# A change to a kernel

A Trainium2 kernel in raw Bass. Each change is traced through the code before it is run; then its result is given, and at the end why.

## The inputs

From the reference program:

~~~python
D_MODEL = 1024
BATCH = 1
SEQ = 2048
DEPTH = 1
MEM_LEN = 256
MLA_HEADS = 8
QK_NOPE_DIM = 64
QK_ROPE_DIM = 32
V_HEAD_DIM = 64
Q_LORA_RANK = 256
KV_LORA_RANK = 128
ROPE_THETA = 10000.0
Q_BLOCK = 128
CONV_WIDTH = 512
CONV_KSIZE = 3
XATTN_HEADS = 4
XATTN_HEAD_DIM = 128
N_GROUPS = 8
EXPERTS_PER_GROUP = 8
N_EXPERTS = N_GROUPS * EXPERTS_PER_GROUP
TOP_K_IN_GROUP = 2
EXPERT_FF = 256
DISPATCH_BLOCK = 128
N_BRANCHES = 2
EPS = 1e-6
COL_CQ = Q_LORA_RANK
COL_CKV = COL_CQ + KV_LORA_RANK
COL_KROPE = COL_CKV + QK_ROPE_DIM
COL_CONV = COL_KROPE + 3 * CONV_WIDTH
IN_COLS = COL_CONV + N_BRANCHES * D_MODEL
kernel_name = "hybrid_mla_shortconv_gated_hmoe_block"
~~~

The reference program's inputs, by name, type and shape:

~~~text
x: float32 [1, 2048, 1024]
mem: float32 [1, 256, 1024]
positions: int32 [1, 2048]
g_mix: float32 [1, 1024]
w_in: float32 [1, 1024, 4000]
b_gate: float32 [1, 2048]
g_cq: float32 [1, 256]
w_uq: float32 [1, 256, 768]
g_ckv: float32 [1, 128]
w_ukv: float32 [1, 128, 1024]
conv_w: float32 [1, 3, 512]
w_branch_a: float32 [1, 512, 1024]
w_branch_b: float32 [1, 512, 1024]
w_out: float32 [1, 1024, 1024]
g_xattn: float32 [1, 1024]
g_mem: float32 [1, 1024]
w_q_mem: float32 [1, 1024, 512]
w_kv_mem: float32 [1, 1024, 1024]
w_o_mem: float32 [1, 512, 1024]
g_moe: float32 [1, 1024]
w_router_group: float32 [1, 1024, 8]
b_router_group: float32 [1, 8]
w_router_expert: float32 [1, 1024, 64]
b_router_expert: float32 [1, 64]
w_gate_up: float32 [1, 64, 1024, 512]
w_down: float32 [1, 64, 256, 1024]
g_final: float32 [1024]
~~~

## The kernel

This version passes the check below. Parts that the changes do not touch are left out, as marked.

~~~python
import math
from contextlib import ExitStack
import numpy as np
import concourse.bass as bass
from concourse import mybir
P = 128
D = 1024
KD = D // P
T = 2048
NT = T // P
CH = 512
CM = 256
NC_ = T // CH
TQ = CH // P
# ... lines 15 to 19 left out
XH, XD = 4, 128
G, EG = 8, 8
E = G * EG
FF = 256
OVF = T * 2 // P - 1
NB = E + OVF + 1
EPS = 1e-6
RAW = 4
# ... lines 28 to 36 left out
I32 = mybir.dt.int32
U32 = mybir.dt.uint32
AX = mybir.AxisListType.X
C_ID, C_INV, C_SGN, C_ONE, C_COL, C_ROW, C_END = 0, 128, 129, 130, 133, 261, 262
V_CONV, V_BG, V_CQ, V_CKV, V_GX, V_GM, V_END = 0, 12, 28, 30, 31, 39, 47
class Scope:
    def __init__(self, nc, ctx, tag):
        self.nc, self.ctx, self.tag = nc, ctx, tag
    def sb(self, name, shape, dt=F32):
        return self.ctx.enter_context(self.nc.sbuf_tensor(f"{self.tag}_{name}", shape, dt))
    def at(self, name, shape, dt, offset):
        return self.nc.alloc_sbuf_tensor_at(f"{self.tag}_{name}", shape, dt, offset=offset)
    def ps(self, name, shape, dt=F32):
        return self.ctx.enter_context(self.nc.psum_tensor(f"{self.tag}_{name}", shape, dt))
    def sem(self, name):
        return self.ctx.enter_context(self.nc.semaphore(f"{self.tag}_{name}"))
    def kept(self, name):
        return self.nc.alloc_semaphore(f"{self.tag}_{name}")
# ... lines 55 to 58 left out
        def _(pool):
            runs = []
            for n in used:
                if runs and runs[-1][1] == n:
                    runs[-1][1] = n + 1
                else:
                    runs.append([n, n + 1])
            for a, b in runs:
                pool.sem_clear(range(a, b))
# ... lines 68 to 77 left out
        s_ = Scope(nc, ctx, "fr")
        hh = [hh0, s_.sb("hh1", [P, KD, CH], F32R)]
        hl = [hl0, s_.sb("hl1", [P, KD, CH], F32R)]
        raw = s_.sb("raw", [P, 2, KD, P])
# ... lines 82 to 104 left out
        ones = s_.sb("ones", [P, P])
# ... lines 106 to 114 left out
        psL = [s_.ps(f"psL{i}", [P, CH]) for i in range(4)]
        x_in = [s_.sem(f"x_in{i}") for i in range(4)]
# ... lines 117 to 122 left out
        w_hi, w_lo, mm_done, evac, y_done, conv_step, angle_step, pos_in, sin_done, signed = (s_.sem(n) for n in (
            "w_hi", "w_lo", "mm", "evac", "y_done", "conv_step", "angle_step", "pos_in", "sin_done", "signed"))
        mem_out, lw_in, ones_set, squared, stat, rooted, inverted, normed, rope_mm, rotated, k_rot, r_done, unit_mm, taken, r_out = (s_.sem(n) for n in (
            "mem_out", "lw_in", "ones_set", "squared", "stat", "rooted", "inverted", "normed", "rope_mm", "rotated", "k_rot", "r_done", "unit_mm", "taken", "r_out"))
        ident = cst[:, C_ID:C_ID + P]
        spare = bcx[:].rearrange("p b r c -> p (b r c)")
# ... lines 129 to 140 left out
        block = ctx.enter_context(nc.Block())
# ... lines 142 to 452 left out
            def link(ins):
                done[0] += 1
                ins.then_inc(angle_step, 1)
                dve.wait_ge(angle_step, done[0])
# ... lines 457 to 564 left out
def attention(nc, cst, masks, qn_d, qr_d, kn_d, kr_d, v_d, o_d, l_d, wk_mem, wv_mem, memT, kmT, vm, kv_in, km_d, vm_d,
# ... lines 566 to 574 left out
        part = [(i, k) for i in range(4 * c, 4 * c + 4) for k in range(c + 1)]
# ... lines 576 to 581 left out
        at = {}
# ... lines 583 to 590 left out
    with ExitStack() as ctx:
        s_ = Scope(nc, ctx, "at")
# ... lines 593 to 606 left out
        mm_ = s_.sb("mm", [P, NT])
# ... lines 608 to 621 left out
        block = ctx.enter_context(nc.Block())
# ... lines 623 to 715 left out
            def products(h, s, u):
                c, j = cols[u]
                off = max(0, j - 4 * c) * P
                pe.wait_ge(lo[u % 2], NU // 2 * h + u // 2 + 1 + PR // 2)
                if j == 0:
                    pe.wait_ge(o_out, 4 * h + c + 1)
                out = psO[c % 2][0:VA, off:CH]
                last = j == 4 * c + 3
                r = u % PR
                nc.tensor.matmul(out, vh[:, s, j, :], ph[:, r, off:CH], start=(j == 0), stop=False)
                nc.tensor.matmul(out, vh[:, s, j, :], pl[:, r, off:CH], start=False, stop=False)
                nc.tensor.matmul(out, vl[:, s, j, :], ph[:, r, off:CH], start=False, stop=last).then_inc(pv, 1)
# ... lines 728 to 892 left out
        def _(pool):
            G_ = nc.gpsimd
# ... lines 895 to 923 left out
def mix(nc, cst, vec, o_d, l_d, conv_d, gates_d, x, w_out, x2_d, wb_raw, wa_raw, wo_lo, ar, lr, aT, mixer, wbp, wap, hh, hl, wqh, wql, w_q, x2_out, bank0):
    NM, NQ = T // CM, CM // P
    PARTS = 4 + 4 + KD
    with ExitStack() as ctx:
        s_ = Scope(nc, ctx, "mx")
# ... lines 929 to 942 left out
        w_hi, w_lo, cv_in, x_in = (s_.sem(n) for n in ("w_hi", "w_lo", "cv_in", "x_in"))
# ... lines 944 to 975 left out
        block = ctx.enter_context(nc.Block())
        @block.sync
        def _(sp):
            def rows(c):
# ... lines 980 to 1042 left out
        def _(pe):
# ... lines 1044 to 1092 left out
        def _(act):
# ... lines 1094 to 1156 left out
        def _(pool):
            G_ = nc.gpsimd
            def conv_low(c, n):
                pool.wait_ge(in_hi, n)
                G_.tensor_tensor(cT[:, 1], cv[:], cT[:, 0], ALU.subtract).then_inc(c_lo, 1)
            def inputs(c):
                conv_low(c, 2 * c + 1)
                pool.wait_ge(in_hi, 2 * c + 2)
                G_.tensor_tensor(aT[:, 1], ar[:], aT[:, 0], ALU.subtract).then_inc(a_lo, 1)
            pool.sem_inc(m_lo, 2)
            conv_low(0, 2)
            def chunk(c, more):
                for j in range(KD):
                    pool.wait_ge(m_hi, KD * c + j + 1)
                    G_.tensor_tensor(mT[:, 1, j, :], m2[:, j % 2, 0, :], mT[:, 0, j, :], ALU.subtract).then_inc(m_lo, 1)
                if more:
                    inputs(c + 1)
            chunks(pool, chunk)
        @block.vector
        def _(dve):
# ... lines 1177 to 1201 left out
            def split_out(i):
                for e, half in enumerate((1, 0)):
                    dve.wait_ge(t_hi, 2 * i + e + 1)
                    ins = V.tensor_tensor(hl[:, 4 * half:4 * half + 4, i * P:(i + 1) * P], turn_space(i, half), hh[:, 4 * half:4 * half + 4, i * P:(i + 1) * P], ALU.subtract)
# ... lines 1206 to 1248 left out
def cross_attention(nc, cst, vec, kmT, vm, km_d, vm_d, w_o, g_moe, w_r, b_r, lg, sel, pre, x2_d, x3_d, h_d, hh, hl, wqh, wql, held_at, x2_out):
    XS = 1.0 / math.sqrt(XD)
    NR = G + E
    with ExitStack() as ctx:
        s_ = Scope(nc, ctx, "xa")
# ... lines 1254 to 1286 left out
        pooled, lower_set, rank_mm, copied = (s_.sem(n) for n in ("pooled", "lower_set", "rank_mm", "copied"))
# ... lines 1288 to 1297 left out
        at = {e: n for n, e in enumerate(order)}
# ... lines 1299 to 1305 left out
        block = ctx.enter_context(nc.Block())
        @block.sync
        def _(sp):
# ... lines 1309 to 1358 left out
        def _(pe):
# ... lines 1360 to 1408 left out
            def values(c, h):
                if h >= 2:
                    pe.wait_ge(o_lo, XH * c + h - 1)
                elif c > 0:
                    pe.wait_ge(added, 8 * c + h - 1)
                for b in range(2):
                    mm = nc.tensor.matmul(psO[h % 2][:], vm[:, b, h * XD:(h + 1) * XD], pT[:, h, b, :], start=(b == 0), stop=(b == 1))
                mm.then_inc(o_mm, 1)
# ... lines 1417 to 1488 left out
        def _(act):
# ... lines 1490 to 1594 left out
        def _(dve):
# ... lines 1596 to 1612 left out
            def split_out(i):
                tile = slice(i % TQ * P, (i % TQ + 1) * P)
                for e, half in enumerate((1, 0)):
                    dve.wait_ge(a_hi, 2 * i + e + 1)
                    f = slice(4 * half, 4 * half + 4)
                    ins = V.tensor_tensor(hl[:, f, tile], tp[half][:], hh[:, f, tile], ALU.subtract)
# ... lines 1619 to 1662 left out
            def link(ins):
                n_[0] += 1
                ins.then_inc(selected, 1)
                dve.wait_ge(selected, n_[0])
# ... lines 1667 to 1743 left out
        def _(pool):
            G_ = nc.gpsimd
            n = [0]
            def link(ins):
                n[0] += 1
                ins.then_inc(pooled, 1)
                pool.wait_ge(pooled, n[0])
            asg, rank = sel["asg"], sel["rank"]
            pool.wait_ge(o_mm, XH * NC_)
            G_.memset(pre["ones"][:], 1.0).then_inc(lower_set, 1)
            G_.tensor_scalar(pre["lower"][:], cst[:, C_COL:C_COL + P], cst[:, C_ROW:C_ROW + 1], None, ALU.is_gt).then_inc(lower_set, 1)
            for a in range(2):
                link(G_.tensor_scalar(pre["low_value"][:, a:a + 1], cst[:, C_ROW:C_ROW + 1], 2.0, float(a), ALU.mult, ALU.add))
            link(G_.tensor_scalar(pre["high_value"][:], cst[:, C_COL:C_COL + NT], 2.0 * P, 2.0 * P, ALU.mult, ALU.add))
            pool.wait_ge(selected, selects(1))
            first = slice(0, 2 * TQ)
            for a in range(2):
                link(G_.tensor_scalar(pre["value_low"][:, a, first, :], asg[:, a, first, :], pre["low_value"][:, a:a + 1], None, ALU.mult))
                link(G_.tensor_tensor(pre["value_high"][:, a, first, :], asg[:, a, first, :], pre["high_value"][:, first].unsqueeze(2).broadcast_to([P, 2 * TQ, E]), ALU.mult))
            pool.wait_ge(copied, 1)
            choose_ranks(G_, link, cst, asg, rank, pre["counted"][:], pre["spare"][:], pre["row_of"], 0, 2 * TQ)
def selects(c):
    return 31 + 32 * c
def select(V, link, lg, sel, cst, c, part):
    tiles = slice(c * CH // P, (c + 1) * CH // P)
    S8, S4 = [P, CH // P, 8], [P, CH // P, G, EG]
    iota8 = cst[:, C_COL:C_COL + 8].unsqueeze(1).broadcast_to(S8)
    gm, ing, ohg, oh = sel["gm"][:, tiles, :], sel["ing"], sel["ohg"], sel["oh"]
    lg = lg[:, c % 2 * (CH // P):(c % 2 + 1) * (CH // P), :]
# ... lines 1773 to 1778 left out
    gl = lg[:, :, 0:G]
# ... lines 1780 to 1782 left out
        link(V.tensor_tensor(sel["pg"][:, tiles, :], gl, gm[:, :, 0:1].broadcast_to(S8), ALU.subtract))
# ... lines 1784 to 1796 left out
    if part in (5, 6):
        a = part - 5
        link(V.scalar_tensor_tensor(sel["expert"][:, a, tiles].unsqueeze(2), sel["ci"][:, 0], 8.0, sel["ci"][:, 1 + a], ALU.mult, ALU.add))
        link(V.tensor_tensor(sel["asg"][:, a, tiles, :].rearrange("p t (g e) -> p t g e", g=G), ohg[:].unsqueeze(3).broadcast_to(S4),
                             oh[:, a].unsqueeze(2).broadcast_to(S4), ALU.mult))
    if part == 7:
        link(V.tensor_tensor(sel["cp"][:, tiles, :], sel["asg"][:, 0, tiles, :], sel["asg"][:, 1, tiles, :], ALU.add))
# ... lines 1804 to 1951 stand in the diff
    if a > 0:
        mm = nc.tensor.matmul(out, ones[:], cp[:, a - 1:b - 1, :], start=False, stop=True)
    return mm
def choose_ranks(G_, link, cst, asg, rank, counted, spare, row_of, a, b):
    for e in range(2):
        link(G_.tensor_tensor(spare, asg[:, e, a:b, :], counted, ALU.mult))
        w = E // 2
        while w > 1:
            link(G_.tensor_tensor(spare[:, :, 0:w], spare[:, :, 0:w], spare[:, :, w:2 * w], ALU.add))
            w //= 2
        link(G_.tensor_tensor(rank[:, e, a:b].unsqueeze(2), spare[:, :, 0:1], spare[:, :, 1:2], ALU.add))
# ... lines 1963 to 1975 stand in the diff
        over_rows = s_.at("over_rows", [P, 2, NT, P], F32, gh_at + half)
        over_pick = s_.at("over_pick", [P, NT, E], F32, gh_at + 3 * half)
        over_of = s_.at("over_of", [P, 2, NT, NB - E], F32, gh_at + 3 * half + 4 * D)
        scan = s_.at("scan", [P, 3, E // 2 + E], F32, gh_at + 3 * half + 8 * D)
        over_int = s_.at("over_int", [P, E], I32, gh_at + 3 * half + 9 * D + 512)
        over_small = s_.at("over_small", [P, 4, 2, NT], F32, gh_at + 3 * half + 10 * D)
        over_block = s_.at("over_block", [P, 2, NT], I32, gh_at + 3 * half + 10 * D + 512)
# ... lines 1983 to 1992 stand in the diff
        psY = [s_.ps(f"psY{i}", [P, CH]) for i in range(2)]
        st = [s_.kept("st0"), s_.kept("st1")]
        iyd = s_.sem("iyd")
        h_hi, h_lo, d_hi, d_lo = (s_.sem(n) for n in ("h_hi", "h_lo", "d_hi", "d_lo"))
        ixd, turned, x_hi, x_lo, used, up, sig, gt, hid, hturn, hcopy, down, ya, yv = (s_.sem(n) for n in (
# ... lines 1998 to 2003 stand in the diff
            with eng.If(n_ovf > 0):
                prepare()
                with eng.Fori(0, OVF) as o:
# ... lines 2007 to 2019 left out
        def _(sp):
            def load(e, r, i):
                sp.dma_start(raw[:, r, i, :], w_exp[bass.ds(e, 1), i].rearrange("a p n -> p (a n)")).then_inc(r_in[r][i], 16)
            def gate_and_up(e, r):
                for i in range(2):
                    sp.wait_ge(w_lo, 2 * e + i + 1)
                    load(e + RAW, r, i)
# ... lines 2027 to 2032 stand in the diff
                for r in range(RAW):
                    gate_and_up(RAW * t + (r + 2), (r + 2) % RAW)
                    way_down(RAW * t + r, r)
# ... lines 2036 to 2039 left out
            for j in (0, 1, 3, 4, 2, 6, 7, 5):
                r, i = 1 + j // 3, j % 3
                e = E - RAW + r
                if i < 2:
                    sp.wait_ge(w_lo, 2 * e + i + 1)
                else:
                    sp.wait_ge(down, e + 1)
                sp.dma_start(raw[:, r, i, :].rearrange("p (t d) -> p t d", d=D),
                             x3_d[2 * j * P:2 * (j + 1) * P, :].rearrange("(t p) d -> p t d", p=P)).then_inc(x3_in[j], 16)
# ... lines 2049 to 2055 left out
        def _(pool):
            def gather(b, s):
                pool.wait_ge(turned, b - 1)
                nc.gpsimd.tensor_copy(ix[:, s:s + 1], rows[:, bass.ds(b, 1)]).then_inc(ixd, 1)
                pool.wait_ge(ixd, b - 1)
                nc.gpsimd.tensor_tensor(idle[:], idle[:], idle[:], ALU.add)
                nc.gpsimd.indirect_dma_start(xg[:, s, :], None, h_d, bass.IndirectOffsetOnAxis(ap=ix[:, s:s + 1].bitcast(U32), axis=0),
                                             bounds_check=T - 1, oob_is_err=False).then_inc(x_in[s], 16)
            def scatter(b, s):
                pool.wait_ge(ya, b + 2)
                pool.wait_ge(yv, b + 2)
                nc.gpsimd.tensor_copy(iy[:, s:s + 1], tab[:, bass.ds(b, 1)]).then_inc(iyd, 1)
                pool.wait_ge(iyd, b + 1)
# ... lines 2069 to 2076 stand in the diff
                for s in range(2):
                    gather(2 * t + s, s)
                    scatter(2 * t + (s - 4), s)
            for b in range(E - 4, E):
# ... lines 2081 to 2087 left out
        def _(pe):
            def turn(b, s, nx, first=False):
                pe.wait_ge(x_in[s], nx)
# ... lines 2091 to 2095 left out
            def gate_up(b, s, free=None):
                if free is not None:
                    pe.wait_ge(hid, free + 1)
                for i in range(2):
                    pe.wait_ge(x_lo, 2 * b + i + 1)
                    pe.wait_ge(w_lo, 2 * b + i + 1)
# ... lines 2102 to 2113 left out
            def go_down(b, s, r, nw):
                pe.wait_ge(r_in[r][2], nw)
# ... lines 2116 to 2120 left out
                pe.wait_ge(d_lo, b + 1)
                pe.wait_ge(ya, b + 1)
                for k in range(2):
                    lo = raw_lo[:, r, 2, k * D:k * D + CH]
# ... lines 2125 to 2130 stand in the diff
            def step(b, t, j, more, more2):
                s = j % 2
                gate_up(b, s, b - 1)
                turn_hidden(b - 1, 1 - s)
# ... lines 2135 to 2145 left out
            def overflow_table():
                pe.wait_ge(over_ready, 1)
                nc.tensor.matmul(psH[0:1, 0, 0:32], over_last[:], cst[0:32, C_ID:C_ID + 32], start=True, stop=True).then_inc(over_mm, 1)
# ... lines 2149 to 2155 left out
        def _(act):
            def weights_high(e, s, r, nw, free=None, parts=(0, 1)):
                for i in parts:
                    act.wait_ge(r_in[r][i], nw)
                    if free is not None:
                        act.wait_ge(used, 2 * free + i + 1)
                    nc.scalar.copy(gh[:, s, i], raw[:, r, i, :].rearrange("p (k n) -> p k n", k=KD // 2)).then_inc(w_hi, 1)
            def take_x(b, s, first=False):
                act.wait_ge(turned, b + 1)
                for i in range(2):
                    if not first:
                        act.wait_ge(used, 2 * b - 2)
                    nc.scalar.copy(xh[:, s, 4 * i:4 * i + 4, :], psX[i][:]).then_inc(x_hi, 1)
            def sigmoid(b, s):
                act.wait_ge(used, 2 * b + 2)
                nc.scalar.activation(sg[:, s, :], psG[s][:, 0:FF], ACT.Sigmoid).then_inc(sig, 1)
            def take_h(b):
# ... lines 2173 to 2175 left out
                nc.scalar.copy(hT[:], psH[:]).then_inc(hcopy, 1)
                nc.scalar.copy(hTh[:], psH[:]).then_inc(h_hi, 1)
            def down_high(b, r, nw):
                act.wait_ge(r_in[r][2], nw)
                if not isinstance(b, int) or b > 0:
                    act.wait_ge(down, b)
                nc.scalar.copy(dh[:], raw[:, r, 2, :].rearrange("p (k n) -> p k n", k=2)[:, :, 0:CH]).then_inc(d_hi, 1)
            def take_y(b, s, n):
                act.wait_ge(down, b + 1)
                if not isinstance(n, int) or n > 0:
# ... lines 2186 to 2191 stand in the diff
            weights_high(1, 1, 1, 16)
            sigmoid(0, 0)
            take_x(1, 1, True)
            weights_high(2, 0, 2, 16, 0, (0,))
            down_high(0, 0, 16)
            def step(b, t, j, more, more2):
# ... lines 2198 to 2225 left out
        def _(dve):
            V = nc.vector
            def weights_low(e, s, r, parts=(0, 1)):
                for i in parts:
                    dve.wait_ge(w_hi, 2 * e + i + 1)
                    V.tensor_tensor(gl[:, s, i], raw[:, r, i, :].rearrange("p (k n) -> p k n", k=KD // 2), gh[:, s, i], ALU.subtract).then_inc(w_lo, 1)
            def take_x(b, s):
                for i in range(2):
                    dve.wait_ge(x_hi, 2 * b + i + 1)
                    V.tensor_tensor(xl[:, s, 4 * i:4 * i + 4, :], psX[i][:], xh[:, s, 4 * i:4 * i + 4, :], ALU.subtract).then_inc(x_lo, 1)
            def hidden(b, s):
                dve.wait_ge(sig, b + 1)
                V.tensor_tensor(sg[:, s, :], psG[s][:, 0:FF], sg[:, s, :], ALU.mult).then_inc(gt, 1)
                dve.wait_ge(gt, b + 1)
                V.tensor_tensor(hm[:, s, :], psG[s][:, FF:], sg[:, s, :], ALU.mult).then_inc(hid, 1)
            def take_h(b):
                dve.wait_ge(h_hi, b + 1)
                V.tensor_tensor(hTl[:], psH[:], hTh[:], ALU.subtract).then_inc(h_lo, 1)
            def down_low(b, r):
# ... lines 2245 to 2250 stand in the diff
            weights_low(1, 1, 1)
            hidden(0, 0)
            take_x(1, 1)
            weights_low(2, 0, 2, (0,))
            down_low(0, 0)
            def step(b, t, j, more, more2):
# ... lines 2257 to 2274 left out
            def overflow_table():
                n = [0]
                def link(ins):
                    n[0] += 1
                    ins.then_inc(over_step, 1)
                    dve.wait_ge(over_step, n[0])
                expert, rank = sel["expert"], sel["rank"]
# ... lines 2282 to 2297 left out
                dve.sem_inc(over_ready, 1)
                small = lambda i: over_small[:, i]
                SE, SO, SR = [P, NT, E], [P, NT, NB - E], [P, NT // 2, P]
# ... lines 2301 to 2319 left out
                dve.sem_inc(over_ready, 1)
                dve.wait_ge(over_mm, 2)
                link(V.tensor_copy(meta[:, 0:32], psH[0:1, 0, 0:32]))
                table = psG[1][:, 0:NB - E]
# ... lines 2324 to 2326 left out
                dve.sem_inc(over_set, 1)
            overflow(dve, more, overflow_table)
def combine(nc, raw, x3_in, y_d, wts, g, out):
    R = 6
    with ExitStack() as ctx:
        s_ = Scope(nc, ctx, "cb")
# ... lines 2333 to 2343 left out
        block = ctx.enter_context(nc.Block())
# ... lines 2345 to 2347 left out
        def _(sp):
            def load(i):
                if i >= R:
                    sp.wait_ge(added, i - R + 1)
                sp.dma_start(ys[:, i % R].rearrange("p a d -> p (a d)"), y_rows[i]).then_inc(y_in[i % R], 16)
            def store(i):
                sp.wait_ge(done, i + 1)
                sp.dma_start(out[i * P:(i + 1) * P, :], yo[:, i % 3, :]).then_inc(stored[i % 3], 16)
            load(0)
            sp.dma_start(gb[:], g.broadcast_to([P, D])).then_inc(g_in, 16)
            for i in range(1, R):
                load(i)
            for i in range(NT):
                if i + R < NT:
                    load(i + R)
                store(i)
            for e in range(3):
                sp.wait_ge(stored[e], 16 * ((NT - e + 2) // 3))
        @block.vector
        def _(dve):
            V = nc.vector
            V.memset(eps[:], EPS).then_inc(eps_set, 1)
            def add(i):
                if i % 2 == 0:
                    dve.wait_ge(x3_in[i // 2], 16)
                dve.wait_ge(y_in[i % R], 16 * (i // R + 1))
                V.scalar_tensor_tensor(x_tile(i), ys[:, i % R, 0, :], wts[:, i, 0:1], x_tile(i), ALU.mult, ALU.add).then_inc(first_added, 1)
                dve.wait_ge(first_added, i + 1)
                V.scalar_tensor_tensor(x_tile(i), ys[:, i % R, 1, :], wts[:, i, 1:2], x_tile(i), ALU.mult, ALU.add).then_inc(added, 1)
            def norm(i):
                dve.wait_ge(rms_done, i + 1)
                V.reciprocal(st[:, i % 2, 2:3], st[:, i % 2, 1:2]).then_inc(rcp_done, 1)
                dve.wait_ge(rcp_done, i + 1)
                if i >= 3:
                    dve.wait_ge(stored[i % 3], 16 * (i // 3))
                if i == 0:
                    dve.wait_ge(g_in, 16)
                V.scalar_tensor_tensor(yo[:, i % 3, :], x_tile(i), st[:, i % 2, 2:3], gb[:], ALU.mult, ALU.mult).then_inc(done, 1)
            add(0)
            for i in range(NT):
                if i + 1 < NT:
                    add(i + 1)
                norm(i)
        @block.scalar
        def _(act):
            act.wait_ge(eps_set, 1)
            for i in range(NT):
                act.wait_ge(added, i + 1)
                if i >= 2:
                    act.wait_ge(rcp_done, i - 1)
                nc.scalar.activation(sq[:], x_tile(i), ACT.Square, accum_out=st[:, i % 2, 0:1]).then_inc(sq_done, 1)
                act.wait_ge(sq_done, i + 1)
                nc.scalar.activation(st[:, i % 2, 1:2], st[:, i % 2, 0:1], ACT.Sqrt, bias=eps[:], scale=1.0 / D).then_inc(rms_done, 1)
def program(nc, a, out):
    def scratch(name, shape, dt=F32):
# ... lines 2403 to 2409 left out
    x2_d, x3_d, h_d = scratch("x2_d", (T, D)), scratch("x3_d", (T, D)), scratch("h_d", (T, D))
    y_d = scratch("y_d", (2 * T, D))
    km_d, vm_d = scratch("km_d", (P, XH * MEM)), scratch("vm_d", (P, MEM // P * XH * XD))
    x = a["x"]
    with ExitStack() as outer:
        g_ = Scope(nc, outer, "all")
        cst = g_.sb("cst", [P, C_END])
# ... lines 2417 to 2424 left out
            e_.sb("both", [P, 2, KD, CH])
# ... lines 2426 to 2449 left out
        expert, rank = (g_.sb(n, [P, 2, NT]) for n in ("expert", "rank"))
        sel_at = -(-nc.sbuf_base // 32) * 32
        lg = g_.sb("lg", [P, 2 * TQ, G + E])
        sel = {n: g_.sb(n, shape, dt) for n, shape, dt in (
            ("gm", [P, NT, 5], F32), ("pg", [P, NT, G], F32), ("ci", [P, 3, TQ, 1], F32), ("ohg", [P, TQ, 8], F32),
            ("oh", [P, 2, TQ, 8], F32), ("ing", [P, TQ, 8], F32),
            ("asg", [P, 2, NT, E], BF16), ("cp", [P, NT, E], BF16))}
        sel["expert"], sel["rank"] = expert, rank
        back_at = -(-nc.sbuf_base // 32) * 32
        tab_at, rows_at, wts_at = back_at, back_at + 4 * 96, back_at + 8 * 96
# ... lines 2460 to 2466 stand in the diff
        with ExitStack() as mid:
            m_ = Scope(nc, mid, "mi")
            kmT = m_.sb("kmT", [P, XH, MEM])
            vm = m_.sb("vm", [P, MEM // P, XH * XD])
            cross_attention(nc, cst, vec, kmT, vm, km_d, vm_d, a["w_o_mem"], a["g_moe"], a["w_r"], a["b_r"], lg, sel, pre, x2_d, x3_d, h_d, hh, hl, wqh, wql, held_at, x2_out)
        clear_semaphores(nc)
        with ExitStack() as back:
            b_ = Scope(nc, back, "ba")
            assert nc.sbuf_base == back_at
            tab = b_.sb("tab", [P, 96], I32)
            rows = b_.sb("rows", [P, 96], I32)
            wts = b_.sb("wts", [P, NT, 2])
            meta = b_.sb("meta", [1, 40], I32)
            counts = b_.sb("counts", [P, E])
            raw_at = -(-nc.sbuf_base // 32) * 32
            raw = b_.sb("raw", [P, RAW, 3, 2 * D])
            raw_lo = b_.at("raw_lo", [P, RAW, 3, 2 * D], F32R, raw_at)
            r_in = [[b_.sem(f"r_in{r}_{i}") for i in range(3)] for r in range(RAW)]
            def load_first_experts(sp):
                for e in range(RAW):
                    for i in range(3):
                        sp.dma_start(raw[:, e, i, :], a["w_exp"][e, i]).then_inc(r_in[e][i], 16)
            xg = b_.sb("xg", [P, 2, D])
            x_in = [b_.sem("x_in0"), b_.sem("x_in1")]
            shared = back.enter_context(ExitStack())
            h_ = Scope(nc, shared, "sh")
            assert nc.sbuf_base == hole_at
            h_.sb("hole", [P, 4608])
# ... lines 2495 to 2504 stand in the diff
    c = np.zeros((P, C_END), np.float32)
    p = np.arange(P)
    c[:, C_ID:C_ID + P] = np.eye(P)
# ... lines 2508 to 2555 left out
~~~

## The check

Each version is built for the chip and then run in the instruction-level simulator with its race detector on. The run must end, and the outputs must be finite and agree with the reference within bounds. A version can fail by a data race, a semaphore race, a deadlock, NaN or inf, wrong values, a read of memory that it has not written, or a refusal by the build. The simulator fills memory that was never written with NaN and refuses most reads of bytes that still belong to an earlier tile. The race detector takes semaphore waits and drains, with what follows from them, as order. Queue order serves between TensorE's matmuls and transposes, except in the row-tile case below; on another engine it does not order a compute instruction's write after an earlier compute instruction's read, whatever the distance. It also counts as data races, when nothing orders them, two engines on one PSUM bank and 32-partition quadrant, reads included; two matmuls from different row tiles of one tiling mode into one bank and quadrant; and two Pool instructions in which different Q7 cores both read or both write the same 16 partitions, the cores being counted from each operand's start partition. A wait on an engine's compute instruction covers its earlier compute instructions. Most reads of SBUF or PSUM bytes last written under another tensor's name are refused, padding included.

## Change 1, to the kernel above

~~~diff
--- before.py
+++ after.py
@@ -1804,148 +1804,141 @@
         for i in range(c * CH // P, (c + 1) * CH // P):
             if i > 0:
                 link(V.tensor_tensor(sel["cp"][:, i, :], sel["cp"][:, i, :], sel["cp"][:, i - 1, :], ALU.add))
-def route(nc, cst, sel, wts, tab, rows, meta, counts, pre, h_d, xg, x_in, raw, r_in, gh, gl, w_hi, w_lo, lg, load_first_experts):
+def route(nc, s_, cst, sel, wts, tab, rows, meta, counts, pre, h_d, xg, x_in, raw, r_in, gh, gl, w_hi, w_lo, lg, load_first_experts,
+          big, cnti, extra, tf, ix, idle, psL, psT, psK, spare_ps):
     A, B = 2 * TQ, 3 * TQ
-    with ExitStack() as ctx:
-        s_ = Scope(nc, ctx, "rt")
-        big = s_.sb("big", [P, 2, TQ, E])
-        cnti = s_.sb("cnti", [P, E], I32)
-        extra = s_.sb("extra", [P, E + 1])
-        tf = s_.sb("tf", [P, E])
-        ix = s_.sb("ix", [P, 3], I32)
-        idle = s_.sb("idle", [1, 8])
-        psL = s_.ps("psL", [P, CH])
-        psT = s_.ps("psT", [P, CH])
-        psK = s_.ps("psK", [P, CH])
-        step_, pooled, ex, mm_k, ready, values_set, rows_one, table, rows_set, idle_set, warm, ixd = (s_.sem(n) for n in (
-            "step", "pooled", "ex", "mm_k", "ready", "values_set", "rows_one", "table", "rows_set", "idle_set", "warm", "ixd"))
-        last_one, copied = s_.sem("last_one"), s_.sem("copied")
-        group_ready, pair_ready = s_.sem("group_ready"), s_.sem("pair_ready")
-        gm, pg, asg, cp, rank = (sel[n] for n in ("gm", "pg", "asg", "cp", "rank"))
-        lower, ones, low_value, high_value, row_of, value_low, value_high, spare = (pre[n] for n in (
-            "lower", "ones", "low_value", "high_value", "row_of", "value_low", "value_high", "spare"))
-        L_ = psL[:].rearrange("p (t e) -> p t e", e=E)
-        block = ctx.enter_context(nc.Block())
-        @block.sync
-        def _(sp):
-            load_first_experts(sp)
-        @block.gpsimd
-        def _(pool):
-            G_ = nc.gpsimd
-            G_.memset(idle[:], 0.0).then_inc(idle_set, 1)
-            G_.tensor_copy(ix[:, 2:3], cst[:, C_ONE + 1:C_ONE + 2]).then_inc(idle_set, 1)
-            pool.wait_ge(idle_set, 2)
-            G_.tensor_tensor(idle[:], idle[:], idle[:], ALU.add)
-            for s in range(2):
-                G_.indirect_dma_start(xg[:, s, :], None, h_d, bass.IndirectOffsetOnAxis(ap=ix[:, 2:3].bitcast(U32), axis=0),
-                                      bounds_check=T - 1, oob_is_err=False).then_inc(warm, 16)
-            n = [0]
-            def link(ins):
-                n[0] += 1
-                ins.then_inc(pooled, 1)
-                pool.wait_ge(pooled, n[0])
-            pool.wait_ge(copied, 1)
-            choose_ranks(G_, link, cst, asg, rank, spare[:, TQ:2 * TQ, :], spare[:, 0:TQ, :], row_of, A, B)
-            pool.sem_inc(rows_one, 1)
-            pool.wait_ge(warm, 32)
-            pool.wait_ge(rows_set, 1)
-            for b in range(2):
-                G_.tensor_copy(ix[:, b:b + 1], rows[:, b:b + 1]).then_inc(ixd, 1)
-                pool.wait_ge(ixd, b + 1)
-                G_.tensor_tensor(idle[:], idle[:], idle[:], ALU.add)
-                G_.indirect_dma_start(xg[:, b, :], None, h_d, bass.IndirectOffsetOnAxis(ap=ix[:, b:b + 1].bitcast(U32), axis=0),
-                                      bounds_check=T - 1, oob_is_err=False).then_inc(x_in[b], 16)
-        @block.tensor
-        def _(pe):
-            def products(a, i):
-                nc.tensor.matmul(psT[:, 0:E], row_of[:, a, i, :], value_low[:, a, i, :], start=(a == 0 and i == 0), stop=False)
-                return nc.tensor.matmul(psT[:, 0:E], row_of[:, a, i, :], value_high[:, a, i, :], start=False, stop=(a == 1 and i == NT - 1))
-            ranks(nc, psL[:, 0:TQ * E], lower, ones, asg, cp, A, B).then_inc(mm_k, 1)
-            for i in range(A):
-                for a in range(2):
-                    products(a, i)
-            pe.wait_ge(values_set, 1)
-            pe.wait_ge(rows_one, 1)
+    step_, ex, mm_k, asg_set, ready, values_set, chosen, columns, table, rows_set, idle_set, warm, rows_at = (s_.sem(n) for n in (
+        "step", "ex", "mm_k", "asg_set", "ready", "values_set", "chosen", "columns", "table", "rows_set", "rt_idle", "warm", "rows_at"))
+    last_one, squared = s_.sem("last_one"), s_.sem("squared")
+    group_ready, pair_ready = s_.sem("group_ready"), s_.sem("pair_ready")
+    gm, pg, asg, cp, rank = (sel[n] for n in ("gm", "pg", "asg", "cp", "rank"))
+    lower, ones, low_value, high_value, row_of, value_low, value_high, minus = (pre[n] for n in (
+        "lower", "ones", "low_value", "high_value", "row_of", "value_low", "value_high", "minus"))
+    L_ = psL.rearrange("p (t e) -> p t e", e=E)
+    def sync(sp):
+        load_first_experts(sp)
+    def gpsimd(pool):
+        G_ = nc.gpsimd
+        G_.memset(idle[:], 0.0).then_inc(idle_set, 1)
+        G_.tensor_copy(ix[:, 2:3], cst[:, C_ONE + 1:C_ONE + 2]).then_inc(idle_set, 1)
+        pool.wait_ge(idle_set, 2)
+        G_.tensor_tensor(idle[:], idle[:], idle[:], ALU.add)
+        for s in range(2):
+            G_.indirect_dma_start(xg[:, s, :], None, h_d, bass.IndirectOffsetOnAxis(ap=ix[:, 2:3].bitcast(U32), axis=0),
+                                  bounds_check=T - 1, oob_is_err=False).then_inc(warm, 16)
+        pool.wait_ge(warm, 32)
+        pool.wait_ge(rows_set, 1)
+        G_.tensor_copy(ix[:, 0:2], rows[:, 0:2]).then_inc(rows_at, 1)
+        pool.wait_ge(rows_at, 1)
+        G_.tensor_tensor(idle[:], idle[:], idle[:], ALU.add)
+        for b in range(2):
+            G_.indirect_dma_start(xg[:, b, :], None, h_d, bass.IndirectOffsetOnAxis(ap=ix[:, b:b + 1].bitcast(U32), axis=0),
+                                  bounds_check=T - 1, oob_is_err=False).then_inc(x_in[b], 16)
+        pool.sem_inc(rows_at, 1)
+    def tensor(pe):
+        def products(a, i):
+            nc.tensor.matmul(psT[:, 0:E], row_of[:, a, i, :], value_low[:, a, i, :], start=(a == 0 and i == 0), stop=False)
+            return nc.tensor.matmul(psT[:, 0:E], row_of[:, a, i, :], value_high[:, a, i, :], start=False, stop=(a == 1 and i == NT - 1))
+        ranks(nc, psL[:, 0:TQ * E], lower, ones, asg, cp, A, B).then_inc(mm_k, 1)
+        for i in range(A):
+            for a in range(2):
+                products(a, i)
+        out = psL[:, TQ * E:2 * TQ * E]
+        pe.wait_ge(asg_set, 1)
+        nc.tensor.matmul(out, lower[:], asg[:, 0, B:NT, :], start=True, stop=False)
+        nc.tensor.matmul(out, lower[:], asg[:, 1, B:NT, :], start=False, stop=False)
+        pe.wait_ge(ready, 1)
+        nc.tensor.matmul(out, ones[:], cp[:, B - 1:NT - 1, :], start=False, stop=True).then_inc(mm_k, 1)
+        nc.tensor.matmul(psK, ones[:], cp[:, NT - 1, :], start=True, stop=True).then_inc(mm_k, 1)
+        pe.wait_ge(values_set, 2)
+        pe.wait_ge(last_one, 1)
+        for i in range(B, NT):
+            products(0, i)
+        pe.wait_ge(columns, 1)
+        for a in range(2):
             for i in range(A, B):
-                for a in range(2):
-                    products(a, i)
-            pe.wait_ge(ready, 1)
-            ranks(nc, psL[:, TQ * E:2 * TQ * E], lower, ones, asg, cp, B, NT).then_inc(mm_k, 1)
-            nc.tensor.matmul(psK[:, 0:E], ones[:], cp[:, NT - 1, :], start=True, stop=True).then_inc(mm_k, 1)
-            pe.wait_ge(values_set, 2)
-            for a in range(2):
-                pe.wait_ge(last_one, a + 1)
-                for i in range(B, NT):
-                    mm = products(a, i)
-            mm.then_inc(table, 1)
-        @block.scalar
-        def _(act):
-            def values(a, b):
-                for e in range(2):
-                    nc.scalar.mul(value_low[:, e, a:b, :], asg[:, e, a:b, :], low_value[:, e:e + 1])
-                for i in range(a, b):
-                    ins = nc.scalar.mul(value_high[:, :, i, :], asg[:, :, i, :], 2.0 * P * (i + 1))
-                ins.then_inc(values_set, 1)
-            act.wait_ge(mm_k, 1)
-            nc.scalar.copy(spare[:, TQ:2 * TQ, :], L_[:, 0:TQ, :]).then_inc(copied, 1)
-            values(A, B)
-            act.wait_ge(group_ready, 1)
-            nc.scalar.activation(pg[:], pg[:], ACT.Exp).then_inc(ex, 1)
-            act.wait_ge(pair_ready, 1)
-            nc.scalar.activation(gm[:, :, 2:3], gm[:, :, 2:3], ACT.Exp).then_inc(ex, 1)
-            act.wait_ge(ready, 1)
-            values(B, NT)
-            for i in range(2):
-                act.wait_ge(r_in[0][i], 16)
-                nc.scalar.copy(gh[:, 0, i], raw[:, 0, i, :].rearrange("p (k n) -> p k n", k=KD // 2)).then_inc(w_hi, 1)
-        @block.vector
-        def _(dve):
-            V = nc.vector
-            n = [0]
-            def link(ins):
-                n[0] += 1
-                ins.then_inc(step_, 1)
-                dve.wait_ge(step_, n[0])
-            def weights_low(i):
-                dve.wait_ge(w_hi, i + 1)
-                V.tensor_tensor(gl[:, 0, i], raw[:, 0, i, :].rearrange("p (k n) -> p k n", k=KD // 2), gh[:, 0, i], ALU.subtract).then_inc(w_lo, 1)
-            last_chunk = NC_ - 1
-            select(V, link, lg, sel, cst, last_chunk, 0)
-            dve.sem_inc(group_ready, 1)
-            for part in range(1, 5):
-                select(V, link, lg, sel, cst, last_chunk, part)
-            dve.sem_inc(pair_ready, 1)
-            for part in range(5, 8):
-                select(V, link, lg, sel, cst, last_chunk, part)
-            dve.sem_inc(ready, 1)
-            dve.wait_ge(mm_k, 2)
-            S4 = [P, 2, TQ, E]
-            link(V.tensor_tensor(big[:], asg[:, :, B:NT, :], L_[:, TQ:2 * TQ, :].unsqueeze(1).broadcast_to(S4), ALU.mult))
-            link(V.tensor_reduce(rank[:, :, B:NT].unsqueeze(3), big[:], AX, ALU.add))
-            for a in range(2):
-                SR = [P, TQ, P]
-                V.tensor_tensor(row_of[:, a, B:NT, :], cst[:, C_COL:C_COL + P].unsqueeze(1).broadcast_to(SR),
-                                rank[:, a, B:NT].unsqueeze(2).broadcast_to(SR), ALU.is_equal).then_inc(last_one, 1)
-            dve.wait_ge(mm_k, 3)
-            link(V.tensor_copy(counts[:], psK[:, 0:E]))
-            dve.wait_ge(table, 1)
-            link(V.tensor_scalar(tf[:], psT[:, 0:E], 0.0, float((1 << 20) + 2 * P), ALU.is_equal, ALU.mult))
-            link(V.scalar_tensor_tensor(tab[:, 0:E], psT[:, 0:E], -2.0 * P, tf[:], ALU.add, ALU.add))
-            link(V.tensor_scalar(rows[:, 0:E], tab[:, 0:E], 1, None, ALU.arith_shift_right))
-            dve.sem_inc(rows_set, 1)
-            weights_low(0)
-            link(V.tensor_scalar(cnti[:], counts[:], 127.0, None, ALU.add))
-            link(V.tensor_scalar(cnti[:], cnti[:], 7, None, ALU.arith_shift_right))
-            link(V.tensor_scalar(extra[:, 0:E], cnti[:], 1.0, 0.0, ALU.subtract, ALU.max))
-            link(V.tensor_reduce(extra[:, E:E + 1], extra[:, 0:E], AX, ALU.add))
-            link(V.tensor_copy(meta[:, 32:33], extra[0:1, E:E + 1]))
-            dve.wait_ge(ex, 2)
-            link(V.tensor_reduce(gm[:, :, 3:4], pg[:], AX, ALU.add))
-            link(V.tensor_scalar(gm[:, :, 4:5], gm[:, :, 2:3], 1.0, None, ALU.add))
-            link(V.tensor_tensor(gm[:, :, 3:4], gm[:, :, 3:4], gm[:, :, 4:5], ALU.mult))
-            link(V.reciprocal(wts[:, :, 0:1], gm[:, :, 3:4]))
-            link(V.tensor_tensor(wts[:, :, 1:2], wts[:, :, 0:1], gm[:, :, 2:3], ALU.mult))
-            weights_low(1)
+                products(a, i)
+        pe.wait_ge(last_one, 2)
+        for i in range(B, NT):
+            mm = products(1, i)
+        mm.then_inc(table, 1)
+    def scalar(act):
+        def values(a, b):
+            for e in range(2):
+                nc.scalar.mul(value_low[:, e, a:b, :], asg[:, e, a:b, :], low_value[:, e:e + 1])
+            for i in range(a, b):
+                ins = nc.scalar.mul(value_high[:, :, i, :], asg[:, :, i, :], 2.0 * P * (i + 1))
+            ins.then_inc(values_set, 1)
+        values(A, B)
+        act.wait_ge(group_ready, 1)
+        nc.scalar.activation(pg[:], pg[:], ACT.Exp).then_inc(ex, 1)
+        act.wait_ge(pair_ready, 1)
+        nc.scalar.activation(gm[:, :, 2:3], gm[:, :, 2:3], ACT.Exp).then_inc(ex, 1)
+        act.wait_ge(asg_set, 1)
+        values(B, NT)
+        act.wait_ge(chosen, 1)
+        for e in range(2):
+            for i in range(A, B):
+                nc.scalar.activation(row_of[:, e, i, :], cst[:, C_COL:C_COL + P], ACT.Square, bias=minus[:, e, i - A:i - A + 1], scale=1.0).then_inc(squared, 1)
+        act.wait_ge(squared, 2 * TQ)
+        nc.scalar.activation(row_of[:, :, A:B, :], row_of[:, :, A:B, :], ACT.Relu, bias=1.0, scale=-1.0).then_inc(columns, 1)
+        for i in range(2):
+            act.wait_ge(r_in[0][i], 16)
+            nc.scalar.copy(gh[:, 0, i], raw[:, 0, i, :].rearrange("p (k n) -> p k n", k=KD // 2)).then_inc(w_hi, 1)
+    def vector(dve):
+        V = nc.vector
+        n = [0]
+        def link(ins):
+            n[0] += 1
+            ins.then_inc(step_, 1)
+            dve.wait_ge(step_, n[0])
+        last_chunk = NC_ - 1
+        select(V, link, lg, sel, cst, last_chunk, 0)
+        dve.sem_inc(group_ready, 1)
+        for part in range(1, 5):
+            select(V, link, lg, sel, cst, last_chunk, part)
+        dve.sem_inc(pair_ready, 1)
+        for part in range(5, 7):
+            select(V, link, lg, sel, cst, last_chunk, part)
+        dve.sem_inc(asg_set, 1)
+        select(V, link, lg, sel, cst, last_chunk, 7)
+        dve.sem_inc(ready, 1)
+        S4 = [P, 2, TQ, E]
+        dve.wait_ge(mm_k, 1)
+        link(V.tensor_tensor(big[:], asg[:, :, A:B, :], L_[:, 0:TQ, :].unsqueeze(1).broadcast_to(S4), ALU.mult))
+        link(V.tensor_reduce(rank[:, :, A:B].unsqueeze(3), big[:], AX, ALU.add))
+        link(V.tensor_scalar(minus[:], rank[:, :, A:B], -1.0, None, ALU.mult))
+        dve.sem_inc(chosen, 1)
+        dve.wait_ge(mm_k, 2)
+        link(V.tensor_tensor(big[:], asg[:, :, B:NT, :], L_[:, TQ:2 * TQ, :].unsqueeze(1).broadcast_to(S4), ALU.mult))
+        link(V.tensor_reduce(rank[:, :, B:NT].unsqueeze(3), big[:], AX, ALU.add))
+        for a in range(2):
+            SR = [P, TQ, P]
+            V.tensor_tensor(row_of[:, a, B:NT, :], cst[:, C_COL:C_COL + P].unsqueeze(1).broadcast_to(SR),
+                            rank[:, a, B:NT].unsqueeze(2).broadcast_to(SR), ALU.is_equal).then_inc(last_one, 1)
+        dve.wait_ge(mm_k, 3)
+        link(V.tensor_copy(counts[:], psK))
+        dve.wait_ge(table, 1)
+        link(V.tensor_scalar(tf, psT[:, 0:E], 0.0, float((1 << 20) + 2 * P), ALU.is_equal, ALU.mult))
+        link(V.scalar_tensor_tensor(tab[:, 0:E], psT[:, 0:E], -2.0 * P, tf, ALU.add, ALU.add))
+        link(V.tensor_scalar(rows[:, 0:E], tab[:, 0:E], 1, None, ALU.arith_shift_right))
+        dve.sem_inc(rows_set, 1)
+        link(V.tensor_scalar(cnti, counts[:], 127.0, None, ALU.add))
+        link(V.tensor_scalar(cnti, cnti, 7, None, ALU.arith_shift_right))
+        link(V.tensor_scalar(extra[:, 0:E], cnti, 1.0, 0.0, ALU.subtract, ALU.max))
+        link(V.tensor_reduce(extra[:, E:E + 1], extra[:, 0:E], AX, ALU.add))
+        link(V.tensor_copy(meta[:, 32:33], extra[0:1, E:E + 1]))
+        dve.wait_ge(ex, 2)
+        link(V.tensor_reduce(gm[:, :, 3:4], pg[:], AX, ALU.add))
+        link(V.tensor_scalar(gm[:, :, 4:5], gm[:, :, 2:3], 1.0, None, ALU.add))
+        link(V.tensor_tensor(gm[:, :, 3:4], gm[:, :, 3:4], gm[:, :, 4:5], ALU.mult))
+        link(V.reciprocal(wts[:, :, 0:1], gm[:, :, 3:4]))
+        link(V.tensor_tensor(wts[:, :, 1:2], wts[:, :, 0:1], gm[:, :, 2:3], ALU.mult))
+        dve.wait_ge(rows_at, 2)
+        for i in range(2):
+            dve.wait_ge(w_hi, i + 1)
+            V.tensor_tensor(gl[:, 0, i], raw[:, 0, i, :].rearrange("p (k n) -> p k n", k=KD // 2), gh[:, 0, i], ALU.subtract).then_inc(w_lo, 1)
+    return sync, gpsimd, tensor, scalar, vector
 def ranks(nc, out, lower, ones, asg, cp, a, b):
     nc.tensor.matmul(out, lower[:], asg[:, 0, a:b, :], start=True, stop=False)
     mm = nc.tensor.matmul(out, lower[:], asg[:, 1, a:b, :], start=False, stop=a == 0)
@@ -1963,13 +1956,13 @@
     for e in range(2):
         for i in range(a, b):
             link(G_.tensor_scalar(row_of[:, e, i, :], cst[:, C_COL:C_COL + P], rank[:, e, i:i + 1], None, ALU.is_equal))
-def experts(nc, cst, h_d, x3_d, w_exp, y_d, tab, rows, meta, raw, raw_lo, r_in, x3_in, xg, x_in, y, gh, gl, w_hi, w_lo, sel, counts, hole_at, gh_at):
+def experts(nc, cst, h_d, x3_d, w_exp, y_d, tab, rows, meta, raw, raw_lo, r_in, x3_in, xg, x_in, y, gh, gl, w_hi, w_lo, sel, counts, hole_at, gh_at,
+            wts, pre, lg, load_first_experts):
     with ExitStack() as ctx:
         s_ = Scope(nc, ctx, "ex")
-        ix = s_.sb("ix", [P, 2], I32)
+        ix = s_.sb("ix", [P, 3], I32)
         iy = s_.sb("iy", [P, 2], I32)
         idle = s_.sb("idle", [1, 8])
-        idle_set = s_.sem("idle_set")
         xh, xl = (s_.at(n, [P, 2, KD, P], F32R, hole_at + 8 * D * i) for i, n in enumerate(("xh", "xl")))
         sg = s_.at("sg", [P, 2, FF], F32, hole_at + 16 * D)
         half = 16 * D
@@ -1983,10 +1976,15 @@
         over_cmp = s_.at("over_cmp", [32, E], F32, gh_at + 3 * half + 11 * D)
         over_last = s_.at("over_last", [32, 1], F32, gh_at + 3 * half + 11 * D + 256)
         over_flag = s_.at("over_flag", [P, NB - E], F32, gh_at + 3 * half + 12 * D)
+        hm_at = -(-nc.sbuf_base // 32) * 32
         hm = s_.sb("hm", [P, 2, FF])
         hT = s_.sb("hT", [P, 2, P])
         hTh, hTl = (s_.sb(n, [P, 2, P], F32R) for n in ("hTh", "hTl"))
+        dh_at = -(-nc.sbuf_base // 32) * 32
         dh = s_.sb("dh", [P, 2, CH], F32R)
+        big = s_.at("big", [P, 2, TQ, E], F32, dh_at)
+        cnti, extra, tf = (s_.at(n, shape, dt, hm_at + at) for n, shape, dt, at in (
+            ("cnti", [P, E], I32, 0), ("extra", [P, E + 8], F32, 256), ("tf", [P, E], F32, 576)))
         psX = [s_.ps(f"psX{i}", [P, 4, P]) for i in range(2)]
         psG = [s_.ps(f"psG{i}", [P, 2 * FF]) for i in range(2)]
         psH = s_.ps("psH", [P, 2, P])
@@ -1998,6 +1996,8 @@
             "ixd", "turned", "x_hi", "x_lo", "used", "up", "sig", "gt", "hid", "hturn", "hcopy", "down", "ya", "yv"))
         over_step, over_ready, over_mm, over_set = (s_.sem(n) for n in ("over_step", "over_ready", "over_mm", "over_set"))
         ident = cst[:, C_ID:C_ID + P]
+        first = route(nc, s_, cst, sel, wts, tab, rows, meta, counts, pre, h_d, xg, x_in, raw, r_in, gh, gl, w_hi, w_lo, lg, load_first_experts,
+                      big, cnti[:], extra, tf[:], ix, idle, psY[0][:], psY[1][:], psH[:, 0, 0:E], psG[1][:])
         block = ctx.enter_context(nc.Block())
         def overflow(eng, run, prepare):
             n_ovf = eng.value_load(meta[0:1, 32:33], min_val=0, max_val=OVF)
@@ -2027,6 +2027,7 @@
             def way_down(e, r):
                 sp.wait_ge(down, e + 1)
                 load(e + RAW, r, 2)
+            first[0](sp)
             for e in range(2):
                 gate_and_up(e, e)
             with sp.Fori(0, E // RAW - 2) as t:
@@ -2069,8 +2070,7 @@
                 nc.gpsimd.tensor_tensor(idle[:], idle[:], idle[:], ALU.add)
                 nc.gpsimd.indirect_dma_start(y_d, bass.IndirectOffsetOnAxis(ap=iy[:, s:s + 1].bitcast(U32), axis=0), y[:, s, :], None,
                                              bounds_check=2 * T - 1, oob_is_err=False).then_inc(st[s], 16)
-            nc.gpsimd.memset(idle[:], 0.0).then_inc(idle_set, 1)
-            pool.wait_ge(idle_set, 1)
+            first[1](pool)
             for b in range(2, 4):
                 gather(b, b % 2)
             with pool.Fori(2, E // 2) as t:
@@ -2125,6 +2125,7 @@
                     for i, (x_, w) in enumerate(((hTh, dh[:, k, :]), (hTl, dh[:, k, :]), (hTh, lo))):
                         mm = nc.tensor.matmul(psY[0][:], x_[:, k, :], w, start=(k == 0 and i == 0), stop=(k == 1 and i == 2))
                 mm.then_inc(down, 1)
+            first[2](pe)
             turn(0, 0, 16, True)
             gate_up(0, 0)
             turn(1, 1, 16)
@@ -2186,6 +2187,7 @@
                     act.wait_ge(st[s], n)
                 nc.scalar.copy(y[:, s, CH:], psY[1][:]).then_inc(yv, 1)
                 nc.scalar.copy(y[:, s, 0:CH], psY[0][:]).then_inc(ya, 1)
+            first[3](act)
             act.sem_inc(ya, 1)
             act.sem_inc(yv, 1)
             take_x(0, 0, True)
@@ -2245,6 +2247,7 @@
                 dve.wait_ge(d_hi, b + 1)
                 V.tensor_tensor(raw_lo[:, r, 2, :].rearrange("p (k n) -> p k n", k=2)[:, :, 0:CH],
                                 raw[:, r, 2, :].rearrange("p (k n) -> p k n", k=2)[:, :, 0:CH], dh[:], ALU.subtract).then_inc(d_lo, 1)
+            first[4](dve)
             dve.sem_inc(hid, 1)
             dve.sem_inc(h_lo, 1)
             take_x(0, 0)
@@ -2460,7 +2463,7 @@
         hole_at = -(-(back_at + 4 * (96 + 96 + 2 * NT + 40 + E)) // 32) * 32 + 4 * (RAW * 3 * 2 * D + 2 * D)
         pre = {n: g_.at(n, shape, dt, offset) for n, shape, dt, offset in (
             ("lower", [P, P], BF16, tab_at), ("ones", [P, P], BF16, rows_at),
-            ("low_value", [P, 2], F32, wts_at), ("high_value", [P, NT], F32, wts_at + 32),
+            ("low_value", [P, 2], F32, wts_at), ("high_value", [P, NT], F32, wts_at + 32), ("minus", [P, 2, TQ], F32, wts_at + 96),
             ("row_of", [P, 2, NT, P], BF16, hole_at), ("value_low", [P, 2, NT, E], BF16, hole_at + 4 * NT * P),
             ("value_high", [P, 2, NT, E], BF16, hole_at + 4 * NT * (P + E)), ("spare", [P, 2 * TQ, E], F32, hole_at + 4 * NT * (P + 2 * E)),
             ("counted", [P, 2 * TQ, E], F32, hole_at + 4 * NT * (P + 2 * E) + 8 * TQ * E))}
@@ -2495,10 +2498,10 @@
             gh_at = -(-nc.sbuf_base // 32) * 32
             gh, gl = (h_.sb(n, [P, 2, 2, KD // 2, 2 * FF], F32R) for n in ("gh", "gl"))
             w_hi, w_lo = b_.sem("w_hi"), b_.sem("w_lo")
-            route(nc, cst, sel, wts, tab, rows, meta, counts, pre, h_d, xg, x_in, raw, r_in, gh, gl, w_hi, w_lo, lg, load_first_experts)
             y = b_.at("y", [P, 2, D], F32, sel_at)
             x3_in = [b_.sem(f"x3_in{i}") for i in range(NT // 2)]
-            experts(nc, cst, h_d, x3_d, a["w_exp"], y_d, tab, rows, meta, raw, raw_lo, r_in, x3_in, xg, x_in, y, gh, gl, w_hi, w_lo, sel, counts, hole_at, gh_at)
+            experts(nc, cst, h_d, x3_d, a["w_exp"], y_d, tab, rows, meta, raw, raw_lo, r_in, x3_in, xg, x_in, y, gh, gl, w_hi, w_lo, sel, counts, hole_at, gh_at,
+                    wts, pre, lg, load_first_experts)
             shared.close()
             combine(nc, raw, x3_in, y_d, wts, a["g_final"], out)
 def constants():
~~~

### Trace

1. Hunks in order.
- `route` loses its block, scope and PSUM tensors. It returns five engine functions and takes `big, cnti, extra, tf, ix, idle, psL, psT, psK`. New semaphores: `asg_set, chosen, columns, rows_at, squared`. Ranks for tiles A..B (8..11) move from Pool to DVE; their `row_of` comes from ACT Square and Relu with bias `minus`. The `weights_low` pair moves to the end of DVE, behind `rows_at >= 2`.
- `experts` signature; `ix` becomes [P,3]; its `idle_set` goes.
- `big` aliases `dh`; `cnti/extra/tf` alias `hm`.
- `route(...)` call: psL=`psY[0]`, psT=`psY[1]`, psK=`psH[:,0,0:E]`.
- `first[0..4]` open each engine's stream, so the block boundary between route and experts goes.
- `minus` at `wts_at + 96`.
- The old `route` call is removed.

2. New operands. `minus` is [P,2,4] fp32, 32 bytes, at `wts_at+96..128`. `high_value` is 64 bytes at +32..96, so they do not overlap; `wts` is [P,16,2] fp32, 128 bytes, so `minus` lies in its last quarter. DVE writes `minus` in `link(V.tensor_scalar(minus[:], ...))` before `chosen`; ACT reads it after `act.wait_ge(chosen, 1)`. DVE overwrites those bytes as `wts` after `dve.wait_ge(table, 1)`; `table` follows `pe.wait_ge(columns, 1)`, and `columns` comes from ACT's Relu after all Squares. That chain orders the overwrite. `low_value` (`wts_at+0..8`) is last read in `values(B, NT)`, reached through `values_set >= 2` and then `table`.
`cnti` 0..256, `extra` 256..544, `tf` 576..832 fit inside `hm` (2048 bytes). `big` is 2·4·64·4 = 2048 bytes within `dh` (4096). Each is written under its own name before its read.

3. ACT one-hot. Square gives (col − rank)², Relu(1 − x) gives 1 at equality and 0 otherwise; bf16 rounding keeps nonzero squares at 1 or more. The 8 Squares raise `squared` to 8 = `2 * TQ`, which the Relu waits for. The values match `is_equal`.

4. Bank psL (`psY[0]`, one 2 KiB bank, columns 0:256 and 256:512). PE order: `ranks(... psL[:, 0:256] ...)` → `mm_k`=1; 32 matmuls into psT; `pe.wait_ge(asg_set, 1)`; two matmuls into `out = psL[:, 256:512]`; `pe.wait_ge(ready, 1)`; the third matmul into `out` → `mm_k`=2.
DVE order: `dve.sem_inc(ready, 1)`, `dve.wait_ge(mm_k, 1)`, then
`link(V.tensor_tensor(big[:], asg[:, :, A:B, :], L_[:, 0:TQ, :]...))`, which reads columns 0:256 of that bank on all 128 partitions.
Is this read kept apart from PE's writes to columns 256:512? DVE has waited only for `mm_k >= 1`, which covers the first `ranks` group alone. PE's matmuls into `out` wait on `asg_set` and `ready`, both raised by DVE before this read; `chosen`, raised after the read, is waited on by ACT only. So after `ready`, the third matmul into `out` and the DVE read are both released with no semaphore between them; the two earlier matmuls after `asg_set` are also unordered with the read. In the removed code ACT copied columns 0:256 (`copied`), Pool waited for it and raised `rows_one`, and PE waited on `rows_one` before writing 256:512. That chain went with the removed lines. The Trainium skill, page "PSUM — Partial Sum Buffer", states that two engines on one bank and quadrant collide even on disjoint columns, and that PSUM must be guarded by bank, not address. The check counts this as a data race. The `start=True` clears only bits, so the data in 0:256 would survive; the conflict is the fault.

5. `values_set`. ACT raises it to 1 in `values(A, B)` and to 2 in `values(B, NT)`. The removed `pe.wait_ge(values_set, 1)` is subsumed by `pe.wait_ge(values_set, 2)`, which now precedes both product groups. `values(B, NT)` reads `asg` after `asg_set`, and parts 5 and 6 are linked before that increment. Nothing stale is read here.

6. psT group. The first matmul is `a == 0 and i == 0` with start; the last is `products(1, 15)` with stop. `psY[1]` is a bank apart from psL, so psL's `start=True` does not clear its bits. psK sits in `psH`, [P,2,128] fp32 = 1 KiB; whether it shares a bank with a neighbour depends on the allocator. DVE reads psK after `mm_k >= 3` and psT after `table`.

7. Pool. Warm gathers → `warm`=32, `rows_set`, copy of `ix[:, 0:2]` → `rows_at`=1, waited; two gathers; `pool.sem_inc(rows_at, 1)` → 2. The wait for 1 can only be met by the copy, since the second increment follows it. The experts' `gather(2, 0)` waits `turned >= 1` before rewriting `ix[:, 0:1]`; `turn(0)` waited on `x_in[0] >= 16`, so the first gather has landed. `gather(3, 1)` likewise uses `turned >= 2`; its own `ixd` counts 1, 2 match `b - 1`. `idle` is set once in `first[1]`.

8. Lost block barrier, `xh`. `xh` lies at `hole_at`, over `row_of`. ACT's `take_x(0, 0, True)` waits `turned >= 1`, which PE raises after `first[2]` ended with its products; MATMULs complete in program order. The overwrite of `row_of` is ordered behind those reads. `xl` follows `x_hi`.

9. `dh` over `big`. ACT `down_high(0, 0, 16)` comes after `sigmoid(0, 0)`, which waits on `used >= 2` from `gate_up(0, 0)`; that waits on `x_lo`, raised by DVE after all its linked uses of `big`. The increment of `used` is in lines left out. `hm` over `cnti/extra/tf` is written by DVE in `hidden`, after the linked reads and `gt`.

10. `y` at `sel_at` overlays `lg, gm, pg, asg`. `take_y` waits on `down`, which follows `d_lo` from DVE after all its route work. `psY[0]` and `psY[1]` reuse by `go_down` is behind the same `d_lo` wait. `meta[32:33]` is loaded in `overflow` on each engine late in the stream; the placement of those calls is mostly left out.

11. Deadlock? DVE waits `mm_k` 1, 2, 3 and `table`; PE needs `values_set`, `last_one`, `columns`; `columns` needs `chosen`, which needs only `mm_k >= 1`. DVE's `rows_at >= 2` needs `rows_set`, raised earlier. `w_hi` 1 and 2 come from ACT after `columns` and the loads issued in `first[0]`. Every wait can be met.

12. Weighing. The build has no visible reason to refuse, and the counts close. The unordered pair of step 4 exists on every schedule, as no wait lies between DVE's read of psL columns 0:256 and PE's writes to columns 256:512 of the same bank. It arises early in the merged block, before any later aliasing matter. The run should stop with a data race on the `psY[0]` bank.

Verdict before the run: it fails with a data race (chance of passing: 5 in 100).

### Result

The version failed with a data race.

~~~text
PsumBankConflict: PSUM bank conflict (core 0): DVE READ(ex_psY0) and the earlier PE WRITE(ex_psY0) both use PSUM bank 5, partitions 0-31, and nothing orders them: the earlier instruction is PE instruction #9653 and engine DVE is only synchronized with PE instructions through #9618.
Prior Instruction I-16902 :  PE Matmult wait:S[ex_ready]>=1 out=[dt.float32@ex_psY0_set+256:[[512, 128], [1, 256]]] in=[dt.bfloat16@all_cp_set+704:[[1024, 128], [1, 256]], dt.bfloat16@all_ones_13205_set:[[128, 128], [1, 128]]] start_tensor_calc=False stop_tensor_calc=True tile_size=(128, 128) tile_position=(0, 0)  update:S[ex_mm_k]++1
Current Instruction I-18325 : DVE TensorTensor wait:S[ex_mm_k]>=1 out=[dt.float32@ex_big_16431_set:[[512, 128], [1, 512]]] in=[dt.bfloat16@all_asg_set+512:[[2048, 128], [1024, 2], [1, 256]], dt.float32@ex_psY0_set:[[512, 128], [0, 2], [1, 256]]] op=AluOpType.mult  update:S[ex_step]++1
~~~

## Trying a fix

Step 4 found this pair: PE #9653, the third matmul into ex_psY0 columns 256:512, against the DVE TensorTensor waiting only for ex_mm_k>=1, synchronized through #9618, in bank 5. The unused argument spare_ps, psG[1], can hold the second rank group, keeping both engines free.

~~~diff
--- before.py
+++ after.py
@@ -1816,4 +1816,5 @@
         "lower", "ones", "low_value", "high_value", "row_of", "value_low", "value_high", "minus"))
     L_ = psL.rearrange("p (t e) -> p t e", e=E)
+    M_ = spare_ps.rearrange("p (t e) -> p t e", e=E)
     def sync(sp):
         load_first_experts(sp)
@@ -1844,5 +1845,5 @@
             for a in range(2):
                 products(a, i)
-        out = psL[:, TQ * E:2 * TQ * E]
+        out = spare_ps[:, 0:TQ * E]
         pe.wait_ge(asg_set, 1)
         nc.tensor.matmul(out, lower[:], asg[:, 0, B:NT, :], start=True, stop=False)
@@ -1911,5 +1912,5 @@
         dve.sem_inc(chosen, 1)
         dve.wait_ge(mm_k, 2)
-        link(V.tensor_tensor(big[:], asg[:, :, B:NT, :], L_[:, TQ:2 * TQ, :].unsqueeze(1).broadcast_to(S4), ALU.mult))
+        link(V.tensor_tensor(big[:], asg[:, :, B:NT, :], M_[:, 0:TQ, :].unsqueeze(1).broadcast_to(S4), ALU.mult))
         link(V.tensor_reduce(rank[:, :, B:NT].unsqueeze(3), big[:], AX, ALU.add))
         for a in range(2):
~~~

After the patch PE writes psY[0] once before mm_k reaches 1 and leaves it alone until go_down, behind d_lo. The second group in psG[1] is read after mm_k >= 2. The next writer, gate_up(1, 1), waits for x_lo and w_lo from DVE's later work, so that bank is ordered too. No count changes. The remaining risk is a second fault in the merged block, perhaps at a left-out line, which the early stop hid. Chance of passing: 83 in 100.

The patched version passed the check.

The run confirms that a separate bank for the second group removes the conflict; it was not run on a chip. The patch cures the fault, adds no wait and gives up no overlap. The forecast's "PE writes psY[0] once" is false: `ranks` issues three matmuls there before `mm_k` reaches 1. Its account of `psG[1]`'s next writer and of `psY[0]` until `go_down` is a guess at left-out lines.

## Why change 1 failed

The rule is in the Trainium skill, page "PSUM — Partial Sum Buffer": two engines on one bank and quadrant collide even on disjoint columns.

The passing kernel also used both halves of `psL`, protected by the chain of `copied` and `rows_one` that step 4 names.

On a chip, overlapping accesses would raise `PSUM_COLLISION` and could return wrong reads, by the same page (not run).

The trace in hindsight. Step 4 decided it. One claim is false: step 10 puts the reuse of `psY[1]` by `go_down` "behind the same `d_lo` wait". Every line of `go_down` after that wait is printed, and its matmuls there write `psY[0]` alone. The slip did not touch the verdict.

Several steps rested on left-out lines. Step 9 flagged the increment of `used`, and step 10 the `overflow` calls. Steps 7 and 8 also depend, unflagged, on where PE raises `turned`.

The trace named no second fault. The patched version keeps `psH`, `psY[1]`, `meta` and the SBUF aliases unchanged, which settles those doubts for the checker only.

To carry over. When a change moves a PSUM read to another engine or removes the semaphore chain that followed it, list every matmul into the same bank and quadrant, disjoint columns included, and either find the waits that order each one against the read or move one side to another bank, as the patch did. A wait for the producing group alone does not hold back later matmuls there.
